# A change to a kernel

A Trainium2 kernel in raw Bass. Each change is traced through the code before it is run; then its result is given, and at the end why.

## The inputs

From the reference program:

~~~python
D_MODEL = 1024
BATCH = 1
SEQ = 256
DEPTH = 2
GRID_W = 64
CTX_LEN = 256
HEAD_DIM = 64
A_HEADS = 8
A_KV_HEADS = 2
A_GROUP = A_HEADS // A_KV_HEADS
B_HEADS = 4
C_GROUPS = 4
C_GROUP_DIM = 64
C_WIDTH = C_GROUPS * C_GROUP_DIM
POOL_WINDOWS = (2, 4, 8, 16)
NA_WIN_ROWS = 8
NA_WIN_COLS = 16
Q_BLOCK = 128
ROPE_THETA = 10000.0
AXIS_ROPE_DIM = HEAD_DIM // 2
N_BRANCHES = 3
D_FF = 2816
N_EXPERTS = 8
TOP_K = 2
D_FF_EXPERT = 3584
N_DENSE_LAYERS = (DEPTH + 1) // 2
N_MOE_LAYERS = DEPTH // 2
EPS = 1e-6
A_Q = A_HEADS * HEAD_DIM
A_KV = A_KV_HEADS * HEAD_DIM
B_W = B_HEADS * HEAD_DIM
IN_SPLITS = (A_Q, A_KV, A_KV, B_W, B_W, B_W, C_WIDTH, N_BRANCHES * D_MODEL)
IN_COLS = sum(IN_SPLITS)
kernel_name = "hybrid_parallel_gqa_natten_pool_moe_diffusion"
_drawn_inputs = setup_inputs
def setup_inputs(seed: int = 0) -> dict:
    key = jax.random.key(seed)
    ks = jax.random.split(key, 32)
    f32 = jnp.float32
    D = D_MODEL
    def nrm(k, shape, scale):
        return jax.random.normal(k, shape, f32) * scale
    return {
        "x": nrm(ks[0], (BATCH, SEQ, D), 1.0),
        "c": nrm(ks[1], (BATCH, D), 1.0),
        "ctx": nrm(ks[2], (BATCH, CTX_LEN, D), 1.0),
        "c_ctx": nrm(ks[3], (D,), 1.0),
        "w_mod": nrm(ks[4], (DEPTH, D, 6 * D), 0.5 * D ** -0.5),
        "b_mod": nrm(ks[5], (DEPTH, 6 * D), 0.02),
        "norm1_g": 1.0 + nrm(ks[6], (DEPTH, D), 0.02),
        "norm2_g": 1.0 + nrm(ks[7], (DEPTH, D), 0.02),
        "w_in": nrm(ks[8], (DEPTH, D, IN_COLS), D ** -0.5),
        "q_norm_g": 1.0 + nrm(ks[9], (DEPTH, HEAD_DIM), 0.02),
        "k_norm_g": 1.0 + nrm(ks[10], (DEPTH, HEAD_DIM), 0.02),
        "na_rel_bias": nrm(ks[11], (DEPTH, B_HEADS, 2 * NA_WIN_ROWS - 1, 2 * NA_WIN_COLS - 1), 0.5),
        "pool_w": nrm(ks[12], (DEPTH, C_GROUPS, C_GROUP_DIM, C_GROUP_DIM), C_GROUP_DIM ** -0.5),
        "pool_scale": 1.0 + nrm(ks[13], (DEPTH, C_WIDTH), 0.1),
        "w_branch_a": nrm(ks[14], (DEPTH, A_Q, D), A_Q ** -0.5),
        "w_branch_b": nrm(ks[15], (DEPTH, B_W, D), B_W ** -0.5),
        "w_branch_c": nrm(ks[16], (DEPTH, C_WIDTH, D), C_WIDTH ** -0.5),
        "w_out": nrm(ks[17], (DEPTH, D, D), D ** -0.5),
        "ffn_w1": nrm(ks[18], (N_DENSE_LAYERS, D, D_FF), D ** -0.5),
        "ffn_w3": nrm(ks[19], (N_DENSE_LAYERS, D, D_FF), D ** -0.5),
        "ffn_w2": nrm(ks[20], (N_DENSE_LAYERS, D_FF, D), D_FF ** -0.5),
        "router_w": nrm(ks[21], (N_MOE_LAYERS, D, N_EXPERTS), D ** -0.5),
        "router_b": nrm(ks[22], (N_MOE_LAYERS, N_EXPERTS), 0.01),
        "moe_w1": nrm(ks[23], (N_MOE_LAYERS, N_EXPERTS, D, D_FF_EXPERT), D ** -0.5),
        "moe_w3": nrm(ks[24], (N_MOE_LAYERS, N_EXPERTS, D, D_FF_EXPERT), D ** -0.5),
        "moe_w2": nrm(ks[25], (N_MOE_LAYERS, N_EXPERTS, D_FF_EXPERT, D), D_FF_EXPERT ** -0.5),
        "final_g": 1.0 + nrm(ks[26], (D,), 0.02),
    }
def setup_inputs(seed=0):
    import zlib
    import numpy as np
    out = dict(_drawn_inputs(seed))
    spreads = {}
    factors = {'norm1_g': 7.039,
     'norm2_g': 3.814,
     'q_norm_g': 8.0,
     'k_norm_g': 8.0,
     'na_rel_bias': 5.724,
     'router_b': 4.63,
     'final_g': 2.79}
    for name, (base, spread) in spreads.items():
        noise = np.random.default_rng([zlib.crc32(name.encode()), seed]).standard_normal(out[name].shape)
        drawn = base * np.exp(spread * noise) if base else spread * noise
        out[name] = __import__('jax').numpy.asarray(drawn.astype(out[name].dtype))
    for name, factor in factors.items():
        out[name] = (out[name] * factor).astype(out[name].dtype)
    return out
~~~

## The kernel

This version passes the check below. Parts that the changes do not touch are left out, as marked.

~~~python
from contextlib import ExitStack
import numpy as np
import concourse.bass as bass
from concourse import mybir
F32 = mybir.dt.float32
F32R = mybir.dt.float32r
I32 = mybir.dt.int32
ALU = mybir.AluOpType
ACT = mybir.ActivationFunctionType
AX = mybir.AxisListType.X
P = 128
D = 1024
DC = D // P
S = 256
T = 2 * S
# ... lines 16 to 18 left out
GRID_W = 64
# ... lines 20 to 23 left out
N_EXPERTS = 8
F_EXPERT = 3584
GROUPS = F_EXPERT // 512
SLOTS = 96
PASSES = -(-S // SLOTS)
EPS = 1e-6
SLAB = 2048
RING = 3
MOE_RING = 14
# ... lines 33 to 36 left out
for _name, _n in (("ident", P), ("ones", P), ("eps", 1), ("fold", 8), ("perm", P), ("before", P), ("blk2", 32), ("cos", S),
                  ("sin", S), ("wmask", GRID_W), ("iota", PASSES * SLOTS), ("lower", 64), ("pick", 8), ("rank_at", 8),
                  ("spare", 8)):
# ... lines 40 to 45 left out
for _name, _n in (("bmod", 48), ("g1", DC), ("g2", DC), ("gq", 1), ("gk", 1), ("pscale", 2)):
# ... lines 47 to 49 left out
for _name, _n in (("final", DC), ("cond", 2 * DC), ("rw", DC * N_EXPERTS), ("rb", N_EXPERTS)):
# ... lines 51 to 88 left out
def schedule():
    slabs, fills = [], []
    def mod(i):
        if i not in MOD_AT_START and i not in OUT_OF_RING:
            slabs.extend([("mod", 2 * i), ("mod", 2 * i + 1)])
        if i % 2 == 0:
            fills.append(("mod", i // 2))
    def turned_mod(g):
        fills.append(("turned_mod", g))
    def norm(key):
        fills.append(("stat", key))
    def last_blocks(key):
        for s in (CTX, LAT):
            for i, name in enumerate(LAST_BLOCKS[key]):
                fills.append(name + (s,))
                if (s, i) == (LAT, 0):
                    fills.append(("stat", key, CTX))
# ... lines 106 to 111 left out
    for layer in range(DEPTH):
        for s in IN_ORDER[layer]:
            slabs.append(("in", layer, s))
# ... lines 115 to 119 left out
        else:
            fills.extend(("in", 1, ("bk", m, CTX)) for m in range(2))
            fills.append(("stat", (1, 1), LAT))
            fills.append(("in", 1, ("av", 0)))
            fills.extend(("in", 1, ("bk", m, LAT)) for m in range(2))
            fills.append(("in", 1, ("av", 1)))
        fills.extend(("in", layer, n) for n in names)
        if layer == 0:
            fills.extend(("in", 0, ("bq", m)) for m in range(2))
            fills.append(("qkstat", 0))
# ... lines 130 to 133 left out
            fills.append(("rope", 0, 4))
        else:
            fills.append(("kb", 1))
            fills.extend(("in", 1, n) for n in [("bq", 0), ("bq", 1), ("bv", 0)])
            fills.append(("qkstat", 1))
            fills.extend(("rope", 1, j) for j in range(5))
            fills.append(("in", 1, ("bv", 1)))
            fills.append(("qkturn", 1))
# ... lines 142 to 150 left out
        else:
            fills.append(("router_bias",))
# ... lines 153 to 160 left out
        for j in range(4):
            slabs.extend(("in", layer, W_IN_GATE + 4 * b + j) for b in range(3))
            fills.extend(("gate", layer, j, b, m) for b in range(3) for m in range(2))
            slabs.append(("proj", layer, j))
            fills.extend(("proj", layer, j, b, m) for b in range(3) for m in range(2))
        for j in range(4):
            slabs.append(("out", layer, j))
            if layer or j < 2:
                fills.extend(("out", layer, j, m) for m in range(2))
        if layer == 0:
            last_blocks((0, 2))
            for part, n in enumerate(PART_CHUNKS):
                for s in range(n // 2):
                    slabs.extend([("w1", part, s), ("w3", part, s)])
                    names = [("w1", part, s, 0), ("w1", part, s, 1), ("w3", part, s, 0), ("w3", part, s, 1)]
                    if (part, s) == (0, 0):
                        fills.extend(name + (CTX,) for name in names[0:2])
                        fills.append(("stat", (0, 2), LAT))
# ... lines 179 to 182 left out
                for j in range(4):
                    slabs.append(("w2", part, j))
# ... lines 185 to 187 left out
    fills.append(("logit",))
    norm((1, 2))
    fills.append(("fold",))
    fills.extend(("turn", i) for i in range(3))
    fills.append(("prefix",))
    return {k: n for n, k in enumerate(slabs)}, {k: n for n, k in enumerate(fills)}
SLABS, FILLS = schedule()
SPLITS = {k: n for n, k in enumerate(k for k in SLABS if is_split(k))}
# ... lines 196 to 198 left out
def place_before(key):
    if key in OWN_PLACE or IN_TURN.index(key) < 2:
        return None
    return IN_TURN[IN_TURN.index(key) - 2]
SHARED = [("in", 0, 0), ("in", 0, 1), ("out", 0, 3), ("w2", 2, 3)]
SHARED += [("in", 1, s) for s in (1, W_IN_BQ, W_IN_BV, W_IN_U, *range(W_IN_GATE, 19))]
SHARED += [(kind, 1, j) for kind in ("proj", "out") for j in range(4)]
SHARED.sort(key=SPLITS.get)
def last_fill(slab):
    kind = slab[0]
    if kind == "in":
# ... lines 210 to 215 left out
    if kind == "proj":
        return ("proj", slab[1], slab[2], 2, 1)
    if kind == "out":
        last = ("out", slab[1], slab[2], 1)
    elif kind in ("w1", "w3"):
# ... lines 221 to 225 left out
for _g in range(GROUPS):
    EXPERT_SLABS += [("up", _g, _i) for _i in range(4)]
    if _g:
        EXPERT_SLABS += [("down", _g - 1, _i) for _i in range(2)]
EXPERT_SLABS += [("down", GROUPS - 1, _i) for _i in range(2)]
EXPERT_AT = {k: n for n, k in enumerate(EXPERT_SLABS)}
N_EXPERT_SLABS = len(EXPERT_SLABS)
ROUNDS = N_EXPERT_SLABS // MOE_RING
assert ROUNDS * MOE_RING == N_EXPERT_SLABS
STEPS = N_EXPERTS * GROUPS
STREAM = []
for _n in range(STEPS):
    STREAM += [("up", _n, _i) for _i in range(4)]
    if _n:
        STREAM += [("down", _n - 1, _i) for _i in range(2)]
# ... lines 241 to 246 stand in the diff
RANK_AT = (0, 5, 1, 2, 6, 3, 4, 7)
WIDE = 5
SLOTS_AT = [SLOTS if rank < WIDE else 64 for rank in RANK_AT]
assert PASSES * SLOTS >= S + SLOTS - min(SLOTS_AT)
GATHERS = ((0,), (1, 2), (3, 4), (5, 6), (7,))
PLACE_AT = (0, 1, 2, 0, 1, 2, 3, 0)
GATHER_OF = {e: n for n, experts in enumerate(GATHERS) for e in experts}
GATHERED_BEFORE = N_EXPERTS - len(GATHERS)
def groups_at(e):
    return SLOTS_AT[e] // 32
# ... lines 257 to 259 left out
def build(nc, a):
    with ExitStack() as ctx:
        base = -(-nc.sbuf_base // 32) * 32
        def at(name, kb, shape, dt=F32):
            return nc.alloc_sbuf_tensor_at(name, shape, dt, offset=base + -(-int(kb * 1024) // 32) * 32)
# ... lines 265 to 268 left out
        ring = [at(f"slab{i}", 8 * i, [P, DC, 256]) for i in range(RING)]
# ... lines 270 to 282 left out
        M = at("M", 164, [P, 2, T])
# ... lines 284 to 296 left out
        PT = at("PT", 172, [P, 4, 4, S])
# ... lines 298 to 301 left out
        SQ_SUM, SQ = ({k: at(f"{n}{k[0]}{k[1]}", kb_ if k in ((0, 2), (1, 1)) else kb, [P, T])
                       for k in ((0, 1), (0, 2), (1, 1), (1, 2))}
                      for n, kb, kb_ in (("SQ_SUM", 176, 96), ("SQ", 180, 98)))
# ... lines 305 to 310 left out
        COND_ROW = at("COND_ROW", 164, [P, 2, D])
        row_slab = [at(f"row_slab{i}", kb, [P, 2, D]) for i, kb in enumerate((172, 180, 148))]
        CONST = at("CONST", 189, [P, N_CONST])
        VEC = at("VEC", 195, [P, N_VEC])
        kb = 195 + N_VEC * 4 / 1024
        small = {}
        for name, n in (("cond", 34 * DC), ("modrow", 512), ("mod0", 96), ("mod1", 96), ("scale1", 2 * DC), ("scale2", 2 * DC),
                        ("rms", 4), ("rrms", 4), ("qks", 32), ("qkr", 32), ("k_sums", 8), ("k_rms", 8), ("k_rrms", 8),
                        ("gq8", 1), ("router", 32 * DC), ("router_bias", N_EXPERTS),
                        ("sqrt", 1), ("mx", 48), ("nm", 48), ("rs", 48), ("ri", 48), ("t1", S)):
            kb = -(-kb * 1024 // 32) * 32 / 1024
# ... lines 322 to 329 stand in the diff
        HE = at("HE", 132, [P, 4, DC, SLOTS])
        SE = at("SE", 160, [P, 2, 384])
        GT = at("GT", 163, [P, 2, 384])
        GE = at("GE", 166, [P, 2, 3, P])
        YTOK_HI = at("YTOK_HI", 173, [SLOTS, D], F32R)
        YTOK_LO = at("YTOK_LO", 169, [SLOTS, D], F32R)
        YLAST = at("YLAST", 180, [SLOTS, 256])
        YMOVED = at("YMOVED", 180, [64, 512])
        SLOT_W = at("SLOT_W", 182, [SLOTS, 2])
        ONEHOT = at("ONEHOT", 177, [P, 2, 2, SLOTS], F32R)
        WEIGHTED = at("WEIGHTED", 188, [P, 2, SLOTS])
# ... lines 341 to 346 left out
        W, POS = (at(n, 150 + i / 8, [P, 2, N_EXPERTS + 1]) for i, n in enumerate(("W", "POS")))
# ... lines 348 to 351 left out
        W_AT, POS_AT, POS_OVER = (at(n, 186.5 + i / 8, [P, 2, N_EXPERTS + 1]) for i, n in enumerate(
            ("W_AT", "POS_AT", "POS_OVER")))
        RM, RSUM, RINV = (at(n, 150.5 + i / 8, [P, 2]) for i, n in enumerate(("RM", "RSUM", "RINV")))
        COUNT = at("COUNT", 151, [P, 8], I32)
# ... lines 356 to 369 left out
        def mod_vec(layer, part, chunk, stream):
            col = (part * DC + chunk) * 2 + (1 - stream)
            return MOD[layer][:, col:col + 1]
# ... lines 373 to 381 left out
        slab_in = [sem(f"slab_in{i}") for i in range(RING)]
# ... lines 383 to 426 left out
        moe_in = [sem(f"moe_in{i}") for i in range(MOE_RING)]
# ... lines 428 to 431 left out
        slab_used = sem("slab_used")
# ... lines 433 to 442 left out
        def wait_full(eng, key):
            n = FILLS[key]
            eng.wait_ge(full[n % BANKS], n // BANKS + 1)
        def wait_taken(eng, key):
            n = FILLS[key]
            eng.wait_ge(free[n % BANKS], n // BANKS + 1)
        def wait_mod(eng, i):
            if i % 2:
                wait_full(eng, ("mod", i // 2))
            else:
                eng.wait_ge(first_pair_made, i // 2 + 1)
        def freed(key):
            return free[FILLS[key] % BANKS]
        def wait_parts(eng, key):
            eng.wait_ge(lo_pool, SPLITS[key] + 1)
            if key in SHARED:
                eng.wait_ge(lo_dve, SHARED.index(key) + 1)
        def low_part(eng, engine, key, lo_col, hi_col, done):
            n, at = SPLITS[key], SLABS[key]
            eng.wait_ge(hi_ready, n + 1)
            eng.wait_ge(slab_in[at % RING], 16 * (at // RING + 1))
            raw, hi, lo = (t[:].rearrange("p k n -> p (k n)")[:, lo_col:hi_col]
                           for t in (ring[at % RING], w_hi[SPLIT_PLACE[key]], w_lo[SPLIT_PLACE[key]]))
# ... lines 466 to 468 left out
        def slab_size(key):
            return PART_CHUNKS[key[1]] * 256 if key[0] == "w2" else SLAB
        LOW_BY_DVE = (0, 3, 4)
        LOW_BY_POOL = (1, 2, 5, 6, 7)
        def wait_first_h_low(eng, c):
            if c in LOW_BY_DVE:
                eng.wait_ge(h_lo_dve[0, 1], LOW_BY_DVE.index(c) + 1)
            else:
                eng.wait_ge(h_lo_ready, LOW_BY_POOL.index(c) + 1)
        def wait_h_low(eng, key, c, s):
            eng.wait_ge(h_lo_dve[key], DC * s + c + 1)
        def stream_cols(s):
            return slice(S * s, S * s + S)
        def x_range(layer):
            return (0, T) if layer == 0 else (S, T)
        def root_col(layer, j, g, stream):
            tiles, first = (4, 2 * stream) if layer == 0 else (2, 0)
            return 2 * (j * tiles + first) + g
        def streams_of(layer):
            return (CTX, LAT) if layer == 0 else (LAT,)
        def lat_col(layer):
            return S if layer == 0 else 0
# ... lines 491 to 497 stand in the diff
        down = [bank[2], bank[3]]
        gath = [bank[4], turned[0]]
        wt_bank = pv_bank
        last_gath = gath + [up[1], turned[1]]
        scatter_banks = gath + [turned[1], gath[0]]
        pair_gath = gath + [turned[1], wt_bank]
        first_gath = gath + down
        LAST_CHUNKS = (6, 7)
        def most_tokens(eng):
            eng.wait_ge(counts_ready, 2)
            return eng.value_load(MAXI[0:1, 0:1], min_val=0, max_val=S + SLOTS)
        def overflow_steps(eng, most, body, skip, final):
            with eng.If(most > SLOTS):
                eng.wait_ge(out_done, 16 * DC // 2)
                with eng.Fori(0, N_EXPERTS) as e:
                    count = eng.value_load(COUNT[0:1, bass.ds(e, 1)], min_val=0, max_val=S + SLOTS)
                    for again in range(1, PASSES):
                        i = e * (PASSES - 1) + (N_EXPERTS + again - 1)
                        with eng.If(count > SLOTS * again):
                            body(e, i, again)
                            eng.wait_ge(x_added, i * 4 + 4)
                            eng.sem_inc(step_over, 1)
                        with eng.Else():
# ... lines 521 to 524 left out
        def _(sp):
            def slab_source(key):
                kind = key[0]
                if kind == "mod":
                    return a["w_mod"][key[1]]
                if kind == "in":
                    return a["w_in"][key[1] * 19 + key[2]]
                if kind == "proj":
                    return a["w_proj"][key[1] * 4 + key[2]]
                if kind == "out":
                    return a["w_out"][key[1] * 4 + key[2]]
                _, part, i = key
                if kind in ("w1", "w3"):
                    return a["ffn_" + kind][sum(PART_CHUNKS[:part]) // 2 + i]
                return a[f"ffn_w2_{part}"][i]
            def load_slab(n, key):
                if n >= RING:
                    before = order[n - RING]
                    if is_split(before):
                        wait_parts(sp, before)
                    else:
                        wait_mod(sp, before[1] // 2)
                dst = ring[n % RING].rearrange("p k n -> p (k n)")[:, 0:slab_size(key)]
                sp.dma_start(dst, slab_source(key)).then_inc(slab_in[n % RING], 16)
            order = list(SLABS)
            def start_mod(i):
                for m in range(2):
                    sp.dma_start(start_slab[2 * i + m][:].rearrange("p k n -> p (k n)"),
                                 a["w_mod"][2 * START_PAIRS[i] + m]).then_inc(start_in[i], 16)
            def side_load(i):
                n = OUT_OF_RING.index(i)
                if n < 2:
                    wait_full(sp, ("in", 0, ("u", 1)))
                else:
                    wait_mod(sp, OUT_OF_RING[n - 2])
                for m in range(2):
                    sp.dma_start(side_slab[2 * (n % 2) + m][:].rearrange("p k n -> p (k n)"), a["w_mod"][2 * i + m])\
                        .then_inc(side_in[n % 2], 16)
            ffn_at = SLABS["w1", 0, 0]
            row_at = iter(range(len(ROW_SLABS)))
            def row_loads(n):
                if n == 4:
                    wait_full(sp, ("w3", 0, 0, 1, LAT))
                    sp.dma_start(COND_ROW[:].rearrange("p a n -> p (a n)"), a["cond_row"]).then_inc(cond_row_in, 16)
                for _ in range(ROW_LOADS.get(n, 0)):
                    r = next(row_at)
                    if r >= 3:
                        sp.wait_ge(rows_made, row_sums(r - 2))
                    sp.dma_start(row_slab[r % 3][:].rearrange("p a n -> p (a n)"), a["w_mod_rows"][r])\
                        .then_inc(row_in[r % 3], 16)
            sp.dma_start(VEC[:], a["vecs"]).then_inc(vecs_in, 16)
            start_mod(0)
            sp.dma_start(XT[:].rearrange("p k n -> p (k n)"), a["xt"]).then_inc(x_in, 16)
            sp.dma_start(CONST[:, 0:N_FIRST_CONST], a["consts"][:, 0:N_FIRST_CONST]).then_inc(consts_in, 16)
# ... lines 579 to 583 left out
            for n in range(2, len(order)):
                if n == RING:
                    sp.dma_start(CONST[:, N_FIRST_CONST:N_CONST], a["consts"][:, N_FIRST_CONST:N_CONST])\
                        .then_inc(rest_of_consts_in, 16)
                if order[n] == ("in", 1, W_IN_BV):
                    wait_full(sp, last_fill(("in", 1, W_IN_BK)))
                    sp.dma_start(POOL[:].rearrange("p a g n -> p (a g n)"), a["pool_mat"]).then_inc(pool_in[1], 16)
                    sp.dma_start(BIAS[:].rearrange("p a h n -> p (a h n)"), a["rel_bias"][1]).then_inc(bias_in[1], 16)
                load_slab(n, order[n])
                if n >= ffn_at:
                    row_loads(n - ffn_at)
                if order[n][0] == "mod" and order[n][1] % 2 == 0:
                    i = order[n][1] // 2
                    if i == MOD_FIRST + 2:
                        side_load(i - 1)
                        side_load(i + 1)
                    elif i > MOD_FIRST + 2 and i + 1 in OUT_OF_RING:
                        side_load(i + 1)
# ... lines 602 to 612 stand in the diff
            def expert_rest(e, i):
                for k in range(MOE_RING, N_EXPERT_SLABS):
                    wait_slab_used(sp, k - MOE_RING, i)
                    expert_load(k, e)
            def expert_at(p):
# ... lines 618 to 648 stand in the diff
                expert_rest(expert, i)
            def final(again):
                for c in (0, 6, 2, 4):
                    if c in LAST_CHUNKS:
                        sp.wait_ge(out_pool, 2 * again + 2)
                    else:
                        sp.wait_ge(out_ready, 6 * again + c + 2)
                    sp.dma_start(a["out"][:, S * c:S * (c + 2)], OUT[:, c:c + 2, :].rearrange("p k n -> p (k n)"))\
                        .then_inc(out_done, 16)
                if again:
                    sp.wait_ge(out_done, 16 * DC)
            most = most_tokens(sp)
            final(0)
            overflow_steps(sp, most, overflow, lambda: [sp.sem_inc(s, 16 * ROUNDS) for s in moe_in], final)
            sp.wait_ge(out_done, 16 * DC // 2)
        @block.gpsimd
        def _(pool):
# ... lines 666 to 710 left out
            assert next(lo_of, None) is None
# ... lines 712 to 720 left out
        def _(pe):
# ... lines 722 to 728 left out
            def slab(key):
# ... lines 730 to 732 left out
                n = SLABS[key]
                pe.wait_ge(slab_in[n % RING], 16 * (n // RING + 1))
                return (ring[n % RING],)
# ... lines 736 to 744 left out
            def split_chain(out, pairs):
                last = len(pairs) - 1
                for k, (lhs, rhs) in enumerate(pairs):
                    ins = products(out, lhs, rhs, k == 0, k == last)
                return ins
            def chain(out, pairs):
                last = len(pairs) - 1
                for k, (lhs, rhs) in enumerate(pairs):
                    ins = mm(out, lhs, rhs, start=k == 0, stop=k == last)
                return ins
            def mod(i):
# ... lines 756 to 760 left out
                elif i in OUT_OF_RING:
                    n = OUT_OF_RING.index(i)
# ... lines 763 to 776 left out
            def turned_mod(g):
                out = fill(("turned_mod", g))
                wait_taken(pe, ("mod", g))
                for m in range(2):
                    row = 256 * (g % 2) + P * m
                    ins = mm(out[:, 8 * m:8 * m + 8], small["modrow"][:, row:row + P], const("fold"),
# ... lines 783 to 880 left out
            def first_in_proj():
# ... lines 882 to 924 left out
                for s in range(2):
                    pe.wait_ge(lo_dve, SHARED.index(keys[s]) + 1)
# ... lines 927 to 988 left out
            def attention(layer):
                pairs, steps = attention_pairs(layer), attention_steps(layer)
# ... lines 991 to 1017 left out
                def turn(n):
                    stream = pairs[steps[n][0]][2]
                    for g in range(2):
# ... lines 1021 to 1023 left out
                        for t in range(4):
                            if stream == LAT:
                                src = P * t
                            else:
                                kt, qt = divmod(t, 2)
                                src = S * qt + P * kt
# ... lines 1030 to 1237 left out
            def gather_phase(j, out, experts=2):
                n = experts * SLOTS
                for c in range(2):
                    col = P * (2 * j + c)
                    for b in range(2):
                        for t in range(2):
                            src = (HTOK_HI[:, t, col:col + P], HTOK_LO[t][:, col:col + P])[b]
# ... lines 1245 to 1276 left out
            def wait_gathered(rows, j):
                pe.wait_ge((he_ready, he_dve_ready)[j % 2], rows + j // 2 + 1)
            def up_slab(i, w, he, rows, groups=3):
                for kk in range(2):
                    k = 2 * i + kk
                    if rows is not None and kk == 0:
                        wait_gathered(rows, i)
                    ins = token_groups(up, [HE[:, he, k, 32 * t:32 * t + 32] for t in range(groups)], w[:, kk, :],
                                        k == 0, k == DC - 1)
                ins.then_inc(slab_used, 1)
            def down_slab(n, i, w, made, groups=3):
                g = n % GROUPS
                pe.wait_ge(ge_ready, made)
                for kk in range(2):
                    k = 2 * i + kk
                    first, last = g == 0 and k == 0, g == GROUPS - 1 and k == 3
                    rows = [GE[:, n % 2, t, 32 * k:32 * k + 32] for t in range(groups)]
# ... lines 1294 to 1297 left out
                ins.then_inc(slab_used, 1)
# ... lines 1299 to 1301 left out
            def scatter_quarter(n, out, slots=SLOTS):
                for c in range(2):
                    col = P * (2 * n + c)
# ... lines 1305 to 1309 left out
            def stream():
# ... lines 1311 to 1320 left out
                for n in range(STEPS):
                    e, g = divmod(n, GROUPS)
                    gather = next_gather(e) if g == GATHER_AT else None
                    rows = HALF_PHASES * GATHER_OF[e] if g == 0 and e == GATHERS[GATHER_OF[e]][0] else None
# ... lines 1325 to 1356 left out
            def expert(e, i, again):
# ... lines 1358 to 1367 left out
                for g in range(GROUPS):
                    rows = HALF_PHASES * (i - GATHERED_BEFORE) if g == 0 else None
                    if g:
                        pe.wait_ge(gt_ready, i * GROUPS + g)
# ... lines 1372 to 1413 left out
            def skip():
                for s, n in ((gathered, PHASES), (weights_turned, 1), (slab_used, N_EXPERT_SLABS), (scattered, 4)):
                    pe.sem_inc(s, n)
# ... lines 1417 to 1425 left out
        def _(act):
            af = nc.scalar.activation
            hi_of = iter(SPLITS)
            def high_part():
                key = next(hi_of)
                act.wait_ge(slab_in[SLABS[key] % RING], 16 * (SLABS[key] // RING + 1))
# ... lines 1432 to 1600 left out
            def attention(layer):
                pairs, steps = attention_pairs(layer), attention_steps(layer)
                def exps(n):
# ... lines 1604 to 1608 left out
                    for g in range(2):
                        key = ("score", layer, n, g)
                        for qt in (t,) if stream == LAT else range(2):
                            lo, hi = (0, T) if stream == LAT else (S * qt, S * qt + S)
                            col = 4 * p + 2 * qt + g
# ... lines 1614 to 1618 left out
                def turned_copy(n):
                    p, t = steps[n]
                    for g in range(2):
# ... lines 1622 to 1624 left out
                        if pairs[p][2] == LAT:
                            dst = PT[:, (2 * p + g) % 4, :, P * t:P * t + P]
                            src = turned[g][:].rearrange("p (t n) -> p t n", t=4)
                        else:
                            dst = PT[:, (2 * p + g) % 4, 0:2, :]
                            src = turned[g][:].rearrange("p (t n) -> p t n", t=2)
                        af(dst, src, ACT.Copy).then_inc(turned_out[layer], 1)
                def result(p):
                    branch, j, stream = pairs[p]
                    chunk = j if branch == "A" else 4 + j
                    col = lat_col(layer) if stream == LAT else 0
                    act.wait_ge(pv_full[layer], p + 1)
                    af(Y[:, chunk, col:col + S], pv_bank[:, 0:S], ACT.Copy).then_inc(y_ready[layer], 1)
# ... lines 1638 to 1726 left out
            def gathered_out(made, j, place, experts, src):
                act.wait_ge(gathered, made)
                rows = src[:, 0:2 * experts * SLOTS].rearrange("p (c e n) -> p c e n", c=2, e=experts)
# ... lines 1730 to 1734 left out
            def narrow_silu(n):
                af(SE[:, n % 2, 0:256].rearrange("p (b n) -> p b n", b=2),
                   up[0][:].rearrange("p (b w n) -> p b w n", b=2, w=2)[:, :, 0, :], ACT.Silu).then_inc(se_ready, 1)
            def silu(n):
                af(SE[:, n % 2, 0:256].rearrange("p (b n) -> p b n", b=2),
                   up[0][:].rearrange("p (b w n) -> p b w n", b=2, w=2)[:, :, 0, :], ACT.Silu)
                af(SE[:, n % 2, 256:384], up[1][:, 0:P], ACT.Silu).then_inc(se_ready, 1)
# ... lines 1742 to 1772 left out
            def stream():
                for n in range(STEPS):
# ... lines 1775 to 1779 left out
                    act.wait_ge(slab_used, STREAM_AT["up", n, 3] + 1)
                    (silu if groups_at(e) == 3 else narrow_silu)(n)
                    if e and g == 0:
                        act.wait_ge(slab_used, STREAM_AT["down", n - 1, 1] + 1)
                        (token_high_parts if groups_at(e - 1) == 3 else narrow_token_high_parts)(e - 1)
                act.wait_ge(slab_used, STREAM_AT["down", STEPS - 1, 1] + 1)
                (last_token_high_parts if groups_at(N_EXPERTS - 1) == 3 else
                 lambda: narrow_token_high_parts(N_EXPERTS - 1))()
            def expert(e, i, again):
                for j in range(0, PHASES, 2):
                    gathered_out(PHASES * (i - GATHERED_BEFORE) + j + 1, j, 0, 1, gath[0])
                for g in range(GROUPS):
                    wait_slab_used(act, EXPERT_AT["up", g, 3], i)
# ... lines 1793 to 1839 left out
            for i in range(4):
                half, t = divmod(i, 2)
                if i < 3:
                    key = ("turn", i)
                    wait_full(act, key)
                    src = acc(key)
                else:
                    act.wait_ge(last_turn, 1)
                    src = turned[1]
# ... lines 1849 to 1856 left out
            def skip():
                for s, n in ((he_ready, HALF_PHASES), (se_ready, GROUPS), (ytok_hi, 3)):
                    act.sem_inc(s, n)
            def final(again):
                for c in range(DC):
                    act.wait_ge(x_added, 4 * N_EXPERTS * PASSES if again else 4 * (N_EXPERTS - 1) + c // 2 + 1)
# ... lines 1863 to 1865 left out
                af(RMSF[:], up[0][:, 0:S], ACT.Sqrt, scale=1.0 / D, bias=eps).then_inc(final_rms, 1)
# ... lines 1867 to 1873 left out
        def _(dve):
# ... lines 1875 to 1880 left out
            def mod(i):
                if i % 2 == 0:
                    return
                key, row = ("mod", i // 2), 256 * (i // 2 % 2)
                wait_full(dve, key)
                v.tensor_copy(small["modrow"][:, row:row + 256], acc(key)[:, 0:256]).then_inc(freed(key), 1)
            def turned_mod(g):
# ... lines 1888 to 1890 left out
                for q in range(2):
                    chunk = DC * q + 4 * part if g < 2 else DC * part + 4 * q
                    lo = VEC_COLS["bmod", layer][0] + chunk
                    src = acc(key)[:, 0:16].rearrange("p (m a s r) -> p a s m r", m=2, a=2, s=2)[:, q]
# ... lines 1895 to 2155 left out
            def attention(layer):
                pairs, steps = attention_pairs(layer), attention_steps(layer)
# ... lines 2158 to 2212 left out
            def merge(layer):
                nq = S * len(streams_of(layer))
                slabs = []
# ... lines 2216 to 2225 left out
                for j in range(4):
# ... lines 2227 to 2229 left out
                    for b in range(3):
                        for m in range(2):
                            key = ("proj", layer, j, b, m)
                            g = GATE[:, 2 * b + m, 0:nq]
                            dst = M[:, m, 0:nq]
                            wait_taken(dve, ("gate", layer, j, b, m))
                            wait_full(dve, key)
                            if b == 0:
                                if j:
                                    dve.wait_ge(m_lo_ready[layer], 2 * (j - 1) + m + 1)
                                v.tensor_tensor(dst, g, acc(key)[:, 0:nq], ALU.mult).then_inc(freed(key), 1)
                            else:
                                link(v.tensor_tensor(TMP[:, m, 0:nq], g, acc(key)[:, 0:nq], ALU.mult))
                                wait_taken(dve, ("proj", layer, j, b - 1, m))
                                v.tensor_tensor(dst, dst, TMP[:, m, 0:nq], ALU.add).then_inc(freed(key), 1)
# ... lines 2245 to 2265 left out
            def mod_rows(n):
                for _ in range(n):
# ... lines 2268 to 2276 left out
                    col = (part * DC + 2 * i + m) * 2
                    k = row_sums(r) + m * streams
                    if streams == 2:
                        if k:
                            dve.wait_ge(rows_made, k - 1)
                        v.scalar_tensor_tensor(COND_ROW[:, 0, :], w, 1.0, COND_ROW[:, 1, :], ALU.mult, ALU.mult,
                                               accum_out=MOD[layer][:, col + 1:col + 2]).then_inc(rows_made, 1)
                        dve.wait_ge(rows_made, k + 1)
                    v.scalar_tensor_tensor(w, w, 1.0, turned_pair[:], ALU.mult, ALU.mult,
                                           accum_out=MOD[layer][:, col:col + 1]).then_inc(rows_made, 1)
# ... lines 2287 to 2332 left out
            def route():
# ... lines 2334 to 2359 left out
                src = acc(("prefix",))
# ... lines 2361 to 2364 left out
                v.tensor_copy(COUNTF[:], src[:, 16:24]).then_inc(freed(("prefix",)), 1)
# ... lines 2366 to 2402 left out
            def token_low_part(i):
                half, t = divmod(i, 2)
                dve.wait_ge(htok_act, i + 1)
                src = acc(("turn", i)) if i < 3 else turned[1]
# ... lines 2407 to 2410 left out
                if i < 3:
                    dve.sem_inc(freed(("turn", i)), 1)
# ... lines 2413 to 2424 left out
            def gathered_out(made, j, place, experts, src):
                dve.wait_ge(gathered, made)
                rows = src[:, 0:2 * experts * SLOTS].rearrange("p (c e n) -> p c e n", c=2, e=experts)
# ... lines 2428 to 2475 left out
            def narrow_token_low_parts(e, stream_end=False):
                weight = SLOT_W[0:64, e % 2:e % 2 + 1]
                hi, lo = (t[0:64, :].rearrange("p (a b n) -> p a b n", a=2, b=2) for t in (YTOK_HI, YTOK_LO))
                dve.sem_inc(ylast_ready, 1)
# ... lines 2480 to 2491 left out
            def add_quarter(n, made, src):
                dve.wait_ge(scattered, made)
                for c in range(2):
                    x = XT[:, 2 * n + c, S:T]
                    ins = v.scalar_tensor_tensor(x, src[:, S * c:S * c + S],
                                                 mod_vec(1, 5, 2 * n + c, LAT), x, ALU.mult, ALU.add)
                ins.then_inc(x_added, 1)
            def stream():
                for n in range(STEPS):
                    e, g = divmod(n, GROUPS)
# ... lines 2502 to 2511 left out
                    if g == SCATTER_AT and e + 1 < N_EXPERTS:
# ... lines 2513 to 2519 left out
                    if e and g == 0:
                        dve.wait_ge(slab_used, STREAM_AT["down", n - 1, 1] + 1)
                        (token_low_parts if groups_at(e - 1) == 3 else narrow_token_low_parts)(e - 1)
                dve.wait_ge(slab_used, STREAM_AT["down", STEPS - 1, 1] + 1)
                (token_low_parts if groups_at(N_EXPERTS - 1) == 3 else narrow_token_low_parts)(N_EXPERTS - 1, True)
                for n in range(1, 4):
                    add_quarter(n, 4 * (N_EXPERTS - 1) + n + 1, last_gath[n])
                return most
            def expert(e, i, again):
# ... lines 2529 to 2533 left out
                for g in range(GROUPS):
                    gated(g, i * GROUPS + g + 1)
# ... lines 2536 to 2568 left out
            def skip():
                for s, n in ((onehot_ready, 1), (weighted_ready, 1), (he_dve_ready, HALF_PHASES), (gt_ready, GROUPS), (ge_ready, GROUPS),
                             (scatter_ready, 1), (slot_w_ready, 1), (ylast_ready, 3), (ytok_lo, 3), (x_added, 4)):
                    dve.sem_inc(s, n)
# ... lines 2573 to 2582 left out
def constants():
# ... lines 2584 to 2597 left out
    pos = np.stack([t // GRID_W, t % GRID_W], -1).astype(np.float32)
# ... lines 2599 to 2603 left out
    col = p % GRID_W
    start = np.clip(col - 8, 0, GRID_W - 16)
# ... lines 2606 to 2609 left out
    put("lower", (e[None, :] < e[:, None]).reshape(1, 64))
# ... lines 2611 to 2622 left out
    pool = pool.reshape(2, P, 4 * S).transpose(1, 0, 2).reshape(P, -1)
    return c, np.ascontiguousarray(pool)
def slabs(w):
    k, n = w.shape
    w = w.reshape(k // P, P, n // 256, 256).transpose(2, 1, 0, 3)
    return np.ascontiguousarray(w).reshape(n // 256, P, k // P * 256)
def by_chunk(x):
    return x.reshape(-1, P).T
_ORDER = ["w_mod", "w_mod_rows", "cond_row", "w_in", "w_proj", "w_out", "ffn_w1", "ffn_w3", "ffn_w2_0", "ffn_w2_1", "ffn_w2_2", "moe_up",
          "moe_w2", "xt", "vecs", "consts", "pool_mat", "pool_w", "rel_bias"]
def layout(x, c, ctx, c_ctx, w_mod, b_mod, norm1_g, norm2_g, w_in, q_norm_g, k_norm_g, na_rel_bias, pool_w,
           pool_scale, w_branch_a, w_branch_b, w_branch_c, w_out, ffn_w1, ffn_w3, ffn_w2, router_w, router_b,
           moe_w1, moe_w3, moe_w2, final_g):
    a = {}
    heads = np.array([h for j in range(4) for h in (j, 4 + j)])
    cols = (heads[:, None] * HD + np.arange(HD)).reshape(-1)
    w_in = np.concatenate([w_in[:, :, cols], w_in[:, :, 512:]], axis=2)
    a["w_mod"] = np.concatenate([slabs(w) for w in w_mod])[:4 * MOD_GROUPS]
    rows = np.concatenate([w.T for w in w_mod]).reshape(-1, 2, P, D).transpose(0, 2, 1, 3)
    a["w_mod_rows"] = np.ascontiguousarray(rows[4 * MOD_GROUPS:]).reshape(-1, P, SLAB)
    a["cond_row"] = np.ascontiguousarray(np.broadcast_to(
        np.concatenate([c[0], c_ctx]).reshape(1, 2 * D), (P, 2 * D)))
    a["w_in"] = np.concatenate([slabs(w) for w in w_in])
    proj = np.concatenate([w_branch_a[:, cols], w_branch_b, w_branch_c], axis=1)
    a["w_proj"] = np.concatenate([slabs(w) for w in proj])
    a["w_out"] = np.concatenate([slabs(w) for w in w_out])
    a["ffn_w1"], a["ffn_w3"] = slabs(ffn_w1[0]), slabs(ffn_w3[0])
    f0 = 0
# ... lines 2651 to 2660 stand in the diff
    def put(name, value):
        lo, hi = VEC_COLS[name]
        vecs[:, lo:hi] = value
    for l in range(DEPTH):
        put(("bmod", l), by_chunk(b_mod[l]))
        put(("g1", l), by_chunk(norm1_g[l]))
        put(("g2", l), by_chunk(norm2_g[l]))
        put(("gq", l), np.concatenate([q_norm_g[l]] * 2)[:, None])
        put(("gk", l), np.concatenate([k_norm_g[l]] * 2)[:, None])
        put(("pscale", l), by_chunk(pool_scale[l]))
    put("final", by_chunk(final_g))
    put("cond", np.stack([by_chunk(c[0]), by_chunk(c_ctx)], -1).reshape(P, 2 * DC))
    put("rw", router_w[0].reshape(DC, P, N_EXPERTS).transpose(1, 0, 2).reshape(P, -1))
# ... lines 2674 to 2679 left out
    a["pool_w"] = pw.reshape(DEPTH, P, 2 * P)
# ... lines 2681 to 2683 left out
    a["rel_bias"] = np.ascontiguousarray(
        na_rel_bias[:, :, dr, dc].reshape(DEPTH, 4, 2, P, S).transpose(0, 3, 2, 1, 4)).reshape(DEPTH, P, -1)
    return a
def kernel(**inputs):
# ... lines 2688 to 2692 left out
    for name in _ORDER:
        arr = arrays[name]
        aps[name] = nc.dram_tensor(f"in_{name}", arr.shape, mybir.dt.from_np(arr.dtype), kind="ExternalInput").ap()
    aps["out"] = nc.dram_tensor("out_t", (P, DC * S), F32, kind="ExternalOutput").ap()
    build(nc, aps)
    r = run_bass_kernel_spmd(nc, [{f"in_{n}": arrays[n] for n in _ORDER}], core_ids=[0])
    out = np.asarray(r.results[0]["out_t"]).reshape(P, DC, S)
    return np.ascontiguousarray(out.transpose(2, 1, 0)).reshape(1, S, D)
~~~

## The check

Each version is built for the chip and then run in the instruction-level simulator with its race detector on. The run must end, and the outputs must be finite and agree with the reference within bounds. A version can fail by a data race, a semaphore race, a deadlock, NaN or inf, wrong values, a read of memory that it has not written, or a refusal by the build. The simulator fills memory that was never written with NaN and refuses most reads of bytes that still belong to an earlier tile.

## Change 1, to the kernel above

~~~diff
--- before.py
+++ after.py
@@ -241,6 +241,19 @@
 STREAM += [("down", STEPS - 1, _i) for _i in range(2)]
 STREAM_AT = {k: n for n, k in enumerate(STREAM)}
 assert len(STREAM) == N_EXPERTS * N_EXPERT_SLABS
+SINGLE_HOMES = (4, 5)
+LOADS = [(k, 1) for k in range(MOE_RING)]
+for _k in range(MOE_RING, len(STREAM), 2):
+    if _k % MOE_RING in SINGLE_HOMES or _k + 2 == len(STREAM):
+        LOADS += [(_k, 1), (_k + 1, 1)]
+    else:
+        LOADS.append((_k, 2))
+HOME_COUNT = [0] * MOE_RING
+SLAB_IN = {}
+for _k, _n in LOADS:
+    HOME_COUNT[_k % MOE_RING] += 16
+    for _i in range(_n):
+        SLAB_IN[_k + _i] = (_k % MOE_RING, HOME_COUNT[_k % MOE_RING])
 SCATTER_AT, GATHER_AT = 2, 5
 PHASES = DC // 2
 HALF_PHASES = PHASES // 2
@@ -322,8 +335,11 @@
             small[name] = at(f"s_{name}", kb, [P, n])
             kb += n * 4 / 1024
         assert kb <= 207, kb
-        late_kb = [56, 64, 88, 96, 104] + [8 * ((len(SLABS) + i) % RING) for i in range(RING)] + [24, 32, 40, 48, 72, 80]
+        late_kb = [56, 64, 88, 96, 104, 16, 0, 8, 24, 32, 40, 48, 72, 80]
         moe_slab = [at(f"moe_slab{i}", kb_, [P, 2, 1024]) for i, kb_ in enumerate(late_kb)]
+        moe_pair = {i: at(f"moe_pair{i}", late_kb[i], [P, 4, 1024]) for i in range(0, MOE_RING, 2)
+                    if late_kb[i + 1] == late_kb[i] + 8}
+        assert [i for i in range(0, MOE_RING, 2) if i not in moe_pair] == [SINGLE_HOMES[0]]
         assert len(moe_slab) == MOE_RING
         HTOK_HI = at("HTOK_HI", 152, [P, 2, D], F32R)
         HTOK_LO = [at(f"HTOK_LO{t}", kb_, [P, D], F32R) for t, kb_ in enumerate((112, 144))]
@@ -491,7 +507,8 @@
         def wait_expert_slab(eng, k, i):
             eng.wait_ge(moe_in[k % MOE_RING], i * (16 * ROUNDS) + 16 * (k // MOE_RING + 1))
         def wait_stream_slab(eng, k):
-            eng.wait_ge(moe_in[k % MOE_RING], 16 * (k // MOE_RING + 1))
+            home, count = SLAB_IN[k]
+            eng.wait_ge(moe_in[home], count)
         def wait_slab_used(eng, k, i):
             eng.wait_ge(slab_used, i * N_EXPERT_SLABS + k + 1)
         up = [bank[0], bank[1]]
@@ -602,11 +619,12 @@
             def expert_load(k, e):
                 kind, g, i = EXPERT_SLABS[k]
                 if kind == "up":
-                    src, row, n = a["moe_up"], (4 * g + i) * P, GROUPS * 4 * P
+                    src, row, n = a["moe_up"], (2 * g + i // 2) * P, GROUPS * 2 * P
                 else:
-                    src, row, n = a["moe_w2"], (2 * g + i) * P, GROUPS * 2 * P
+                    src, row, n = a["moe_w2"], g * P, GROUPS * P
                 sp.dma_start(moe_slab[k % MOE_RING][:].rearrange("p k n -> p (k n)"),
-                             src[bass.ds(e * n + row, P), :]).then_inc(moe_in[k % MOE_RING], 16)
+                             src[bass.ds(e * n + row, P), SLAB * (i % 2):SLAB * (i % 2) + SLAB])\
+                    .then_inc(moe_in[k % MOE_RING], 16)
             def expert_head(e):
                 for k in range(MOE_RING):
                     expert_load(k, e)
@@ -618,31 +636,35 @@
                 sp.wait_ge(order_ready, 1)
                 return sp.value_load(ORDER[0:1, p:p + 1], min_val=0, max_val=N_EXPERTS - 1)
             expert_of = {}
-            def stream_load(k):
+            def stream_load(k, slabs=1):
                 kind, n, i = STREAM[k]
                 p, g = divmod(n, GROUPS)
-                src, each = (a["moe_up"], 4) if kind == "up" else (a["moe_w2"], 2)
-                row = (each * g + i) * P
+                src, pairs = (a["moe_up"], 2) if kind == "up" else (a["moe_w2"], 1)
+                row, col = (pairs * g + i // 2) * P, SLAB * (i % 2)
                 if p:
                     if p not in expert_of:
                         expert_of[p] = expert_at(p)
-                    rows = src[bass.ds(expert_of[p] * (GROUPS * each * P) + row, P), :]
+                    rows = src[bass.ds(expert_of[p] * (GROUPS * pairs * P) + row, P), col:col + SLAB * slabs]
                 else:
-                    rows = src[row:row + P, :]
-                sp.dma_start(moe_slab[k % MOE_RING][:].rearrange("p k n -> p (k n)"), rows)\
-                    .then_inc(moe_in[k % MOE_RING], 16)
+                    rows = src[row:row + P, col:col + SLAB * slabs]
+                home = k % MOE_RING
+                dst = (moe_pair if slabs == 2 else moe_slab)[home]
+                sp.dma_start(dst[:].rearrange("p k n -> p (k n)"), rows).then_inc(moe_in[home], 16)
             wait_taken(sp, ("proj", 1, 3, 2, 1))
             for k in range(5):
                 stream_load(k)
             for k in range(RING):
                 wait_parts(sp, ("out", 1, 4 - RING + k))
-                stream_load(5 + k)
+                stream_load(late_kb.index(8 * ((len(SLABS) + k) % RING)))
             wait_full(sp, ("out", 1, 3, 1))
             for k in range(5 + RING, MOE_RING):
                 stream_load(k)
-            for k in range(MOE_RING, len(STREAM)):
-                sp.wait_ge(slab_used, k - MOE_RING + 1)
-                stream_load(k)
+            for k, slabs in LOADS[MOE_RING:]:
+                sp.wait_ge(slab_used, k + slabs - MOE_RING)
+                stream_load(k, slabs)
+            for home, count in enumerate(HOME_COUNT):
+                if count < 16 * ROUNDS * N_EXPERTS:
+                    sp.sem_inc(moe_in[home], 16 * ROUNDS * N_EXPERTS - count)
             def overflow(e, i, again):
                 expert = sp.value_load(ORDER[0:1, bass.ds(e, 1)], min_val=0, max_val=N_EXPERTS - 1)
                 expert_head(expert)
@@ -2651,10 +2673,10 @@
     for part, n in enumerate(PART_CHUNKS):
         a[f"ffn_w2_{part}"] = slabs(ffn_w2[0, P * f0:P * (f0 + n)])
         f0 += n
-    w = np.stack([moe_w1[0], moe_w3[0]]).reshape(2, N_EXPERTS, 4, 2, P, GROUPS, 4, P)
-    a["moe_up"] = np.ascontiguousarray(w.transpose(1, 5, 2, 4, 3, 6, 0, 7)).reshape(-1, SLAB)
-    w = moe_w2[0].reshape(N_EXPERTS, GROUPS, 4, 2, 2, 32, D).transpose(0, 1, 3, 2, 5, 4, 6)
-    a["moe_w2"] = np.ascontiguousarray(w).reshape(-1, SLAB)
+    w = np.stack([moe_w1[0], moe_w3[0]]).reshape(2, N_EXPERTS, 2, 2, 2, P, GROUPS, 4, P)
+    a["moe_up"] = np.ascontiguousarray(w.transpose(1, 6, 2, 5, 3, 4, 7, 0, 8)).reshape(-1, 2 * SLAB)
+    w = moe_w2[0].reshape(N_EXPERTS, GROUPS, 4, 2, 2, 32, D).transpose(0, 1, 2, 5, 3, 4, 6)
+    a["moe_w2"] = np.ascontiguousarray(w).reshape(-1, 2 * SLAB)
     xt = np.concatenate([ctx[0], x[0]], axis=0).T.reshape(DC, P, T).transpose(1, 0, 2)
     a["xt"] = np.ascontiguousarray(xt).reshape(P, DC * T)
     vecs = np.zeros((P, N_VEC), np.float32)
~~~

### Trace

1. The hunks, in order.
 - Module: adds `SINGLE_HOMES`, `LOADS`, `HOME_COUNT` and `SLAB_IN`, a load plan with a (semaphore, count) per stream slab.
 - SBUF: `late_kb` becomes a fixed list. `moe_pair` tiles of 16 KiB per partition alias two `moe_slab` tiles.
 - `wait_stream_slab`: waits on the count from `SLAB_IN`.
 - `expert_load`: DRAM rows now 4096 wide, half chosen by `i % 2`.
 - `stream_load`: one or two slabs per DMA. Middle loads go to the home found by `late_kb.index(...)`. The main loop walks `LOADS[14:]`, then `sem_inc` tops up `moe_in`.
 - Host: `moe_up` and `moe_w2` regrouped to rows of `2 * SLAB`.

2. Constants. GROUPS = 7, N_EXPERT_SLABS = 28 + 14 = 42, ROUNDS = 3, STEPS = 56, and STREAM has 336 entries, which is 24 rounds of 14. STREAM is 0..3 up 0; 4..7 up 1; 8,9 down 0; 10..13 up 2; 14,15 down 1. Every even k starts `(up,0/1)`, `(up,2/3)` or `(down,0/1)`, so a pair never straddles a DRAM row block. The pair's column starts at `SLAB * (i % 2)` = 0 and spans 4096.

3. Do the pair tiles cover the right bytes? late_kb = [56, 64, 88, 96, 104, 16, 0, 8, 24, 32, 40, 48, 72, 80]. The pairs are 56/64, 88/96, 0/8, 24/32, 40/48 and 72/80. Home 4 (104) and home 5 (16) do not adjoin, so the assert sees [4] and holds. `[P, 4, 1024]` is 16 KiB per partition, exactly two 8 KiB slabs, and the total footprint is unchanged.

4. Are the three middle loads put where the ring is free? Offsets 16, 0 and 8 are homes 5, 6 and 7. `("out", 1, 1+k)` has slab number len-3+k, ring slot (len+k)%3, offset 8*((len+k)%3). The index lookup returns the home at that offset. `wait_parts` on that slab covers the overwrite. All of homes 5, 6 and 7 are filled once.

5. Do overwrites wait for the last reader? Pair k = 14 waits for `slab_used` ≥ 14+2-14 = 2, so slabs 0 and 1 are consumed. k = 18 and 19 are single, waiting for 5 and 6. Pair 26 waits for 14. k = 334 waits for 321 and k = 335 for 322, so slabs 320 and 321 are consumed. PE increments `slab_used` on the last matmul of each slab, and matmuls finish in program order. Every overwrite is ordered.

6. Does each count identify its DMA? Home 0: slab 0 gives 16; pair 14/15 gives 32 on `moe_in[0]`; pair 28 is issued only after `slab_used` ≥ 16, so no two DMAs are in flight on that semaphore. Home 4 and home 5 get 24 single loads each, reaching 384. Home 12 gets 1 + 22 pair loads + the single 334, also 24, reaching 384. Homes 1, 3, 7, 9 and 11 stay at 16 after the first round. Home 13 gets 16 from slab 13 and 16 from slab 335: HOME_COUNT[13] = 32 and SLAB_IN[335] = (13, 32).

7. Is the host layout consistent? `moe_w2` dims (e, g, 4, 2, 2, 32, D) transposed by (0,1,2,5,3,4,6) give rows e, g, (4,32) = 128 and columns (d3, d4, D) = 2*2*1024. Half i is d3 = i, the old slab i. `moe_up` gives rows e, g, i//2, p and columns i%2, kk, 4, w, 128, with 2048 per half, the old slab contents. Row strides `GROUPS * pairs * P` and the `expert_load` values 14*P and 7*P match. Values are unchanged.

8. The top-up loop: `sp.sem_inc(moe_in[home], 16 * ROUNDS * N_EXPERTS - count)` for counts below 384. The overflow path starts at i = 8, where `wait_expert_slab` expects a base of 8*48 = 384, so the totals are right. Are these increments ordered with the waits that use the same semaphores? For home 1 (likewise 3, 7, 9, 11) the only stream wait is ≥ 16 for slab 1. SP has passed `slab_used` ≥ 322 by then, so PE has passed that wait. 368 more is harmless.

9. Home 13 is different. The last two stream instructions on SP are the wait for `slab_used` ≥ 322 and the DMA for slab 335 `.then_inc(moe_in[13], 16)`. The loop then does `sem_inc(moe_in[13], 352)` with no wait in between. The value before is 16. PE's wait for slab 335 is `moe_in[13] ≥ 32`. SP's increment alone makes it 368, satisfying that wait while the DMA may still be moving data.

10. Does something else close this? The Trainium skill's DMA page says that only the full completion increment shows that the data has landed; issuing a DMA on the queue gives no such order. SP waits on neither `moe_in[13]` nor `slab_used` ≥ 336 before the increment. Slab 334's completion is on `moe_in[12]`, a separate DMA, and the same page says that DMAs through one engine are not ordered. In practice PE has about 13 slabs to work through after 322, so the data would probably have landed and values would be right, but no edge states it. The PE `stream()` lines calling the wait are left out; `wait_stream_slab` with `SLAB_IN` is the printed form of it.

11. Other homes at the end: 12, 4 and 5 are at 384 and get no top-up, so slab 334 is sound. The later `final(0)` and `overflow_steps` only use totals. The DRAM operands `[bass.ds(...), col:col+4096]` are plain 2-D slices, with 128 rows of 16 KiB, legal for an SP DMA.

12. Weighing: layout, homes, pair addresses and reuse waits hold. The one fault is at the stream's end: the wait ≥ 32 on `moe_in[13]` can be met either by slab 335's DMA or by SP's unordered 352. It stands on every input, since the top-up is unconditional. The read of `moe_slab[13]` is unordered too, a data race that follows from it, but the semaphore itself is the first thing a detector would meet. The forecast is a semaphore race.

Verdict before the run: it fails with a semaphore race (chance of passing: 8 in 100).

### Result

The version read memory that it had not written, or went out of bounds.

~~~text
RuntimeError: Attempt to read data for sbuf tensor moe_slab0_143 (id: 100) accessed memory that's potentially conflicting with
  - moe_pair0_157 (line 277, 
~~~

## Trying a fix

The message, cut after "line 277,", refuses a read through `moe_slab0` because the bytes conflict with `moe_pair0`. Line 277 is the `return` of `at`, 264 plus the 13 added lines. Both tensors start at 56 KiB. Slab 0 enters through `moe_slab0`; load (14, 2) then writes homes 0 and 1 through `moe_pair0`. Likely the read of slab 14 through `moe_slab0` is refused. The added `moe_pair` allocation set this off; all six pairs share it. A repair can use one tensor per pair for writes and reads, so `moe_slab` becomes its halves, which mends every use. Step 9's fault is separate and also needs mending: the 352 on `moe_in[13]` follows neither PE's wait for 32 nor slab 335's DMA. Waiting for all 336 slabs supplies that order.

~~~diff
--- before.py
+++ after.py
@@ -337,7 +337,8 @@
         assert kb <= 207, kb
         late_kb = [56, 64, 88, 96, 104, 16, 0, 8, 24, 32, 40, 48, 72, 80]
-        moe_slab = [at(f"moe_slab{i}", kb_, [P, 2, 1024]) for i, kb_ in enumerate(late_kb)]
         moe_pair = {i: at(f"moe_pair{i}", late_kb[i], [P, 4, 1024]) for i in range(0, MOE_RING, 2)
                     if late_kb[i + 1] == late_kb[i] + 8}
+        moe_slab = [moe_pair[i - i % 2][:, 2 * (i % 2):2 * (i % 2) + 2, :] if i - i % 2 in moe_pair
+                    else at(f"moe_slab{i}", kb_, [P, 2, 1024]) for i, kb_ in enumerate(late_kb)]
         assert [i for i in range(0, MOE_RING, 2) if i not in moe_pair] == [SINGLE_HOMES[0]]
         assert len(moe_slab) == MOE_RING
@@ -663,4 +664,5 @@
                 sp.wait_ge(slab_used, k + slabs - MOE_RING)
                 stream_load(k, slabs)
+            sp.wait_ge(slab_used, len(STREAM))
             for home, count in enumerate(HOME_COUNT):
                 if count < 16 * ROUNDS * N_EXPERTS:
~~~

Each pair's DMA and its readers now name one tensor, while homes 4 and 5 keep their own. Addresses and totals stay. SP's wait for 336 needs only loads already issued, so it cannot block them, and it puts every top-up after PE's stream waits. Two risks remain: left-out code may need a tensor where it now receives a slice, and half of a pair is written while ring bytes in the other half are live. A pass is likely. Chance of passing: 82 in 100.

The patched version passed the check.

The pass confirms that shared pair tensors satisfy the ownership check; it was not run on a chip. Which read was refused remains a guess at left-out lines. The shared tensors leave the addresses, loads and reuse waits as they were, so that part of the patch only quiets the check. The added wait removes the race of step 9, but no run tested the wait for 336 alone, so its need rests on the code. That wait also holds back the top-ups of homes 1, 3, 7, 9 and 11, and SP's `most_tokens`, until the stream's last slab is used.

## Why change 1 failed

The check's text supplies the rule: the simulator refuses most reads of bytes that still belong to an earlier tile. Before the change each home was loaded through its own `moe_slab` entry. The change moved home 0's loads after the first round to `moe_pair0`, while a read stayed on `moe_slab0`, as the message shows.

On this point a chip would not be harmed. The overwrite waits for `slab_used` ≥ 2, and `SLAB_IN[14]` demands 32 on `moe_in[0]`, the full completion count that the Trainium skill's DMA page requires.

The trace in hindsight. The gap opens at step 3, whose addresses and sizes are right. It asked "Do the pair tiles cover the right bytes?" and compared only addresses and footprint, as if equal bytes under two names were interchangeable. Step 12's "pair addresses and reuse waits hold" repeated the gap, and its "The one fault is at the stream's end" is false for the same reason.

The fault of steps 9 and 10 is real in the code, because SP's increment is ordered neither after PE's wait nor after the increments which that wait counts. The first run ended with the refused read, and no run reported that race. The forecast named the wrong fault first: the likely refused read comes in the second round of homes, the semaphore race only at the stream's end. The patched version puts the top-up after slab 335's use, so the race is gone.

To carry over. When a change adds a second allocation over the same SBUF bytes and writes or reads through it, follow each byte from the name of its last write to the name of its next read. Matching addresses and correct waits alone do not satisfy this simulator's ownership check.
